# A change to a kernel

A Trainium2 kernel in Tile. Each change is traced through the code before it is run; then its result is given, and at the end why.

## The inputs

From the reference program:

~~~python
D_MODEL = 1024
BATCH = 1
SEQ = 512
DEPTH = 1
CHUNK = 64
EPS = 1e-6
LRU_WIDTH = D_MODEL
LRU_HEADS = 8
LRU_HEAD_DIM = LRU_WIDTH // LRU_HEADS
LRU_CONV = 4
LRU_C = 8.0
CONV_WIDTH = D_MODEL
CONV_GROUPS = 8
CONV_K = 3
N_BRANCHES = 2
IN_COLS = 2 * LRU_WIDTH + 3 * CONV_WIDTH + N_BRANCHES * D_MODEL
PEER_HEADS = 8
PEER_NKEYS = 128
PEER_N = PEER_NKEYS * PEER_NKEYS
PEER_DKEY = 256
PEER_HALF = PEER_DKEY // 2
PEER_TOPK = 16
PEER_BLOCK = 128
kernel_name = "hybrid_rglru_shortconv_peer"
_drawn_inputs = setup_inputs
def setup_inputs(seed: int = 0) -> dict:
    key = jax.random.key(seed)
    ks = jax.random.split(key, 20)
    f = jnp.float32
    L = DEPTH
    def nrm(k, shape, scale):
        return jax.random.normal(k, shape, f) * scale
    x = nrm(ks[0], (BATCH, SEQ, D_MODEL), 1.0)
    norm1_g = 1.0 + nrm(ks[1], (L, D_MODEL), 0.02)
    w_in = nrm(ks[2], (L, D_MODEL, IN_COLS), D_MODEL ** -0.5)
    conv_a_w = nrm(ks[3], (L, LRU_CONV, LRU_WIDTH), LRU_CONV ** -0.5)
    conv_a_b = nrm(ks[4], (L, LRU_WIDTH), 0.01)
    w_a = nrm(ks[5], (L, LRU_HEADS, LRU_HEAD_DIM, LRU_HEAD_DIM), LRU_HEAD_DIM ** -0.5)
    b_a = nrm(ks[6], (L, LRU_WIDTH), 0.01)
    w_x = nrm(ks[7], (L, LRU_HEADS, LRU_HEAD_DIM, LRU_HEAD_DIM), LRU_HEAD_DIM ** -0.5)
    b_x = nrm(ks[8], (L, LRU_WIDTH), 0.01)
    a_init = jax.random.uniform(ks[9], (L, LRU_WIDTH), f, 0.9, 0.999)
    sig = a_init ** (1.0 / LRU_C)
    lru_lambda = jnp.log(sig) - jnp.log1p(-sig)
    conv_b_w = nrm(ks[10], (L, CONV_K, CONV_WIDTH), CONV_K ** -0.5)
    w_out = nrm(ks[11], (L, D_MODEL, D_MODEL), D_MODEL ** -0.5)
    norm2_g = 1.0 + nrm(ks[12], (L, D_MODEL), 0.02)
    peer_wq = nrm(ks[13], (L, D_MODEL, PEER_HEADS * PEER_DKEY), D_MODEL ** -0.5)
    peer_subkeys = nrm(ks[14], (L, PEER_HEADS, 2, PEER_NKEYS, PEER_HALF), PEER_HALF ** -0.5)
    peer_u = nrm(ks[15], (L, PEER_N, D_MODEL), D_MODEL ** -0.5)
    peer_v = nrm(ks[16], (L, PEER_N, D_MODEL), PEER_HEADS ** -0.5)
    final_g = 1.0 + nrm(ks[17], (D_MODEL,), 0.02)
    return {"x": x, "norm1_g": norm1_g, "w_in": w_in, "conv_a_w": conv_a_w, "conv_a_b": conv_a_b,
            "w_a": w_a, "b_a": b_a, "w_x": w_x, "b_x": b_x, "lru_lambda": lru_lambda,
            "conv_b_w": conv_b_w, "w_out": w_out, "norm2_g": norm2_g, "peer_wq": peer_wq,
            "peer_subkeys": peer_subkeys, "peer_u": peer_u, "peer_v": peer_v, "final_g": final_g}
def setup_inputs(seed=0):
    import zlib
    import numpy as np
    out = dict(_drawn_inputs(seed))
    spreads = {}
    factors = {'b_a': 51.297, 'b_x': 38.198, 'final_g': 8.238}
    for name, (base, spread) in spreads.items():
        noise = np.random.default_rng([zlib.crc32(name.encode()), seed]).standard_normal(out[name].shape)
        drawn = base * np.exp(spread * noise) if base else spread * noise
        out[name] = __import__('jax').numpy.asarray(drawn.astype(out[name].dtype))
    for name, factor in factors.items():
        out[name] = (out[name] * factor).astype(out[name].dtype)
    return out
~~~

## The kernel

This version passes the check below.

~~~python
from contextlib import ExitStack, contextmanager
import concourse.bass as bass
import concourse.tile as tile
from concourse import mybir
from concourse.masks import make_identity
from concourse._compat import with_exitstack
F32 = mybir.dt.float32
F32R = mybir.dt.float32r
F16 = mybir.dt.float16
I32 = mybir.dt.int32
U32 = mybir.dt.uint32
AF = mybir.ActivationFunctionType
ALU = mybir.AluOpType
AX = mybir.AxisListType
P = 128
S = 512
D = 1024
KD = D // P
NTT = S // P
HEADS = 8
TOPK = 16
NKEY = 128
NDT = NTT - 1
TD = NDT * P
TG = TD - P
EPS = 1e-6
LRU_C = 8.0
GSC = 16384.0
NEG = -3.0e38
CROWS = [16 // (a + 1) for a in range(16)]
NC = sum(CROWS)
CGROUPS = [(0, 1, 16), (1, 1, 8), (2, 1, 5), (3, 1, 4), (4, 1, 3), (5, 3, 2), (8, 8, 1)]
OC = 8
AHEAD = 6
SPILL = 54
OB = 2
HST = (0,0,0)+(1,)*13+(1,2,2,2)
HB = (6, 6, 0)
HX = (14, 15, 16)
HPRE = 2
WARM = 0
PSEC = 0
WT0 = 2
WTN = 8
HPRO = 1
HPRO2 = 2
GSTEP = (1, 0, 0)
OPOOL = ()
SB = 3
RB = 6
DR = 3
GTAIL = 0.5
LATE = 2
GLEFT = 3
GR = 3
TWO = ("xa", "xc", "cv", "hh", "yb", "gga", "sma")
@with_exitstack
def tile_block(ctx: ExitStack, tc: tile.TileContext, x, w_in, vecs, w_ax, w_out, n2row, w_q, skT,
               uT, u_tab, v_tab, frow, out, dbg=None):
    nc = tc.nc
    sync, act, dve, pool, pe = nc.sync, nc.scalar, nc.vector, nc.gpsimd, nc.tensor
    const = ctx.enter_context(tc.tile_pool(name="const", bufs=1))
    strm = ctx.enter_context(tc.tile_pool(name="strm", bufs=1))
    ps = ctx.enter_context(tc.tile_pool(name="ps", bufs=1, space=bass.MemoryType.PSUM))
    dram = ctx.enter_context(tc.tile_pool(name="dram", bufs=1, space=bass.MemoryType.DRAM))
    def ps_a(name):
        return ps.tile([P, 512], F32, tag="a", name=name, bufs=2)
    def ps_b(name):
        return ps.tile([P, 512], F32, tag="b", name=name, bufs=6)
    ident = const.tile([P, P], F32, name="ident")
    make_identity(nc, ident)
    vec = const.tile([P, 13, KD], F32, name="vec")
    one = const.tile([P, 1], F32, name="one")
    dve.memset(one, 1.0)
    act.activation(one, one, AF.Sqrt)
    x2d = dram.tile([NTT, P, D], F32, name="x2d")
    @contextmanager
    def pinned():
        bb = nc.cur_bb.bb
        n0 = len(bb.instructions)
        yield
        last = {}
        for ins in bb.instructions[n0:]:
            e = ins.engine
            if e in last and e != mybir.EngineType.SP:
                tc.add_manual_dep(ins, last[e].name, mybir.DependencyInfo(
                    mybir.DependencyClass.NoSync, mybir.DependencyReason.DATA), reason="order")
            last[e] = ins
    def dump(name, ap):
        if dbg is not None and name in dbg:
            sync.dma_start(dbg[name], ap)
    def load(src, name, nsub=None):
        raw = strm.tile([P, D], F32, tag="raw", name=f"raw_{name}", bufs=RB)
        dst = raw if nsub is None else raw.rearrange("p (a b) -> p a b", a=nsub)
        sync.dma_start(dst, src)
        return raw
    def split(raw, name, lo_eng, pl=None):
        hi = (pl or strm).tile([P, D], F32R, tag="hi", name=f"hi_{name}", bufs=SB)
        lo = (pl or strm).tile([P, D], F32R, tag="lo", name=f"lo_{name}", bufs=SB)
        act.activation(hi, raw, AF.Copy)
        lo_eng.tensor_tensor(lo, raw, hi, op=ALU.subtract)
        return hi, lo
    def load_split(src, name, lo_eng, nsub=None):
        return split(load(src, name, nsub), name, lo_eng)
    def sumsq(src, dst, pl, name):
        junk = pl.tile([P, D], F32, tag="junk", name=f"nj_{name}", bufs=1)
        act.activation(junk[:, :src.shape[1]], src, AF.Square, accum_out=dst)
    def rstd_of(ss, pl, name):
        n = ss.shape[1]
        ms, y, w = [pl.tile([P, n], F32, tag=f"nst{n}{m}", name=f"nst{m}_{name}", bufs=2) for m in range(3)]
        dve.tensor_scalar(ms, ss, 1.0 / D, EPS, op0=ALU.mult, op1=ALU.add)
        act.activation(y, ms, AF.Sqrt)
        dve.reciprocal(y, y)
        dve.tensor_tensor(w, y, y, op=ALU.mult)
        dve.tensor_tensor(w, w, ms, op=ALU.mult)
        dve.tensor_scalar(w, w, -0.5, 1.5, op0=ALU.mult, op1=ALU.add)
        dve.tensor_tensor(y, y, w, op=ALU.mult)
        return y
    def turn(t, src, r, pts, pl, name):
        dg = pl.tile([P, P], F32, tag="dg", name=f"dg_{name}", bufs=NTT)
        dve.tensor_scalar(dg, ident, r, None, op0=ALU.mult)
        for k in range(KD):
            pe.matmul(pts[k][:, t * P:(t + 1) * P], src[:, k * P:(k + 1) * P], dg, start=True, stop=True)
    def turn_out(pts, g_row, hi, lo):
        for k in range(KD):
            g = vec[:, g_row, k:k + 1]
            act.activation(hi[:, k, :], pts[k], AF.Copy, scale=g)
            dve.scalar_tensor_tensor(lo[:, k, :], pts[k], g, hi[:, k, :], op0=ALU.mult, op1=ALU.subtract)
    def turn_ps(name):
        return [(ps_a if k < 2 else ps_b)(f"pt_{name}_{k}") for k in range(KD)]
    def mm3(pt, wh, wl, xh, xl, ks, start=True, stop=True):
        n = len(ks)
        for m, k in enumerate(ks):
            pe.matmul(pt, wh(k), xh(k), start=start and m == 0, stop=False)
            pe.matmul(pt, wh(k), xl(k), start=False, stop=False)
            pe.matmul(pt, wl(k), xh(k), start=False, stop=stop and m == n - 1)
    a1h = const.tile([P, KD, S], F32R, name="a1h")
    a1l = const.tile([P, KD, S], F32R, name="a1l")
    with ExitStack() as fctx:
        fp = fctx.enter_context(tc.tile_pool(name="fp", bufs=1))
        xs = []
        for t in range(NTT):
            xt = fp.tile([P, D], F32, name=f"x{t}")
            sync.dma_start(xt, x[t * P:(t + 1) * P, :])
            xs.append(xt)
        sync.dma_start(vec, vecs)
        sp = fp.tile([P, KD], F32, name="sp")
        def section(s, c):
            hi, lo = in0.pop() if in0 else load_split(w_in[s * KD + c], f"in{s}_{c}", pool if c * 7 + s < PSEC else dve)
            pt = ps_a(f"pin{s}_{c}") if s % 2 else ps_b(f"pin{s}_{c}")
            mm3(pt, lambda k: hi[:, k * P:(k + 1) * P], lambda k: lo[:, k * P:(k + 1) * P],
                lambda k: a1h[:, k, :], lambda k: a1l[:, k, :], range(KD))
            return pt
        ss1 = fp.tile([P, NTT], F32, name="ss1")
        pts = turn_ps("n1")
        with pinned():
            for n in range(WARM):
                pe.transpose(pts[n % 2][:, :P], ident, ident)
            for t in range(NTT):
                sumsq(xs[t], ss1[:, t:t + 1], fp, f"n1_{t}")
                turn(t, xs[t], rstd_of(ss1[:, t:t + 1], fp, f"n1_{t}"), pts, fp, f"n1_{t}")
            raw = load(w_in[0], "in0_0")
            in0 = [split(raw, "in0_0", dve)]
            turn_out(pts, 11, a1h, a1l)
            pin0 = section(0, 0)
            lam = vec[:, 7, :]
            ab = fp.tile([P, KD], F32, name="sp_ab")
            y = fp.tile([P, KD], F32, name="sp_y")
            z = fp.tile([P, KD], F32, name="sp_z")
            z2 = fp.tile([P, KD], F32, name="sp_z2")
            q = fp.tile([P, KD], F32, name="sp_q")
            act.activation(ab, lam, AF.Abs)
            act.activation(y, ab, AF.Exp, scale=-1.0)
            dve.tensor_scalar(z, y, 2.0, None, op0=ALU.add)
            dve.reciprocal(z, z)
            dve.tensor_tensor(z, z, y, op=ALU.mult)
            dve.tensor_tensor(z2, z, z, op=ALU.mult)
            dve.tensor_scalar(q, z2, 1.0 / 19, 1.0 / 17, op0=ALU.mult, op1=ALU.add)
            for m in (15, 13, 11, 9, 7, 5, 3, 1):
                dve.tensor_tensor(q, q, z2, op=ALU.mult)
                dve.tensor_scalar(q, q, 1.0 / m, None, op0=ALU.add)
            dve.tensor_tensor(q, q, z, op=ALU.mult)
            dve.tensor_scalar(ab, lam, -1.0, 0.0, op0=ALU.mult, op1=ALU.max)
            dve.scalar_tensor_tensor(sp, q, 2.0, ab, op0=ALU.mult, op1=ALU.add)
            dve.tensor_scalar(sp, sp, LRU_C / 2.0, None, op0=ALU.mult)
        ml = fp.tile([P, KD, S], F32R, name="ml")
        mh = fp.tile([P, KD, S], F32R, tag="mh", name="mh", bufs=1)
        def tmp(name, shape=None, dt=F32):
            tag = name.split("_")[0]
            return fp.tile(shape or [P, S], dt, tag=tag, name=name, bufs=2 if tag in TWO else 1)
        def v(row, c):
            return vec[:, row, c:c + 1]
        for c in range(KD):
            pxa = section(0, c) if c else pin0
            xa = tmp(f"xa_{c}", [P, S + 3])
            dve.memset(xa[:, 0:3], 0.0)
            act.activation(xa[:, 3:], pxa, AF.Copy)
            xc = tmp(f"xc_{c}")
            dve.tensor_scalar(xc, xa[:, 0:S], v(0, c), v(4, c), op0=ALU.mult, op1=ALU.add)
            for j in range(1, 4):
                dve.scalar_tensor_tensor(xc, xa[:, j:j + S], v(j, c), xc, op0=ALU.mult, op1=ALU.add)
            xch = tmp(f"xch_{c}", dt=F32R)
            xcl = tmp(f"xcl_{c}", dt=F32R)
            act.activation(xch, xc, AF.Copy)
            dve.tensor_tensor(xcl, xc, xch, op=ALU.subtract)
            wax = tmp(f"wax_{c}", [P, 2, P])
            sync.dma_start(wax, w_ax[c])
            waxh = tmp(f"waxh_{c}", [P, 2, P], F32R)
            waxl = tmp(f"waxl_{c}", [P, 2, P], F32R)
            act.activation(waxh, wax, AF.Copy)
            dve.tensor_tensor(waxl, wax, waxh, op=ALU.subtract)
            pga = section(1, c)
            gga = tmp(f"gga_{c}")
            act.activation(gga, pga, AF.Gelu_apprx_tanh)
            pcb = section(4, c)
            cbs = tmp(f"cbs_{c}")
            act.activation(cbs, pcb, AF.Copy)
            pgt = []
            for g in range(2):
                pt = ps_b(f"pgt{g}_{c}")
                mm3(pt, lambda k: waxh[:, g, :], lambda k: waxl[:, g, :],
                    lambda k: xch, lambda k: xcl, [0])
                pgt.append(pt)
            rg = tmp(f"rg_{c}")
            ig = tmp(f"ig_{c}")
            act.activation(rg, pgt[0], AF.Sigmoid, bias=v(5, c))
            act.activation(ig, pgt[1], AF.Sigmoid, bias=v(6, c))
            th = tmp(f"th_{c}")
            act.activation(th, rg, AF.Tanh, scale=sp[:, c:c + 1])
            sq = tmp(f"sq_{c}")
            act.activation(sq, th, AF.Sqrt)
            rc = tmp(f"rc_{c}")
            dve.tensor_scalar(rc, th, 1.0, None, op0=ALU.add)
            dve.reciprocal(rc, rc)
            aa = tmp(f"aa_{c}")
            dve.tensor_scalar(aa, th, -1.0, 1.0, op0=ALU.mult, op1=ALU.add)
            dve.tensor_tensor(aa, aa, rc, op=ALU.mult)
            dve.scalar_tensor_tensor(sq, sq, 2.0, rc, op0=ALU.mult, op1=ALU.mult)
            dve.tensor_tensor(ig, ig, xc, op=ALU.mult)
            dve.tensor_tensor(sq, sq, ig, op=ALU.mult)
            hh = tmp(f"hh_{c}")
            dve.tensor_tensor_scan(hh, aa, sq, initial=0.0, op0=ALU.mult, op1=ALU.add)
            dve.tensor_tensor(hh, hh, gga, op=ALU.mult)
            pvb = section(2, c)
            cv = tmp(f"cv_{c}", [P, S + 2])
            dve.memset(cv[:, 0:2], 0.0)
            dve.tensor_tensor(cv[:, 2:], pvb, cbs, op=ALU.mult)
            yb = tmp(f"yb_{c}")
            dve.tensor_scalar(yb, cv[:, 0:S], v(8, c), None, op0=ALU.mult)
            for j in range(1, 3):
                dve.scalar_tensor_tensor(yb, cv[:, j:j + S], v(8 + j, c), yb, op0=ALU.mult, op1=ALU.add)
            pbb = section(3, c)
            dve.tensor_tensor(yb, pbb, yb, op=ALU.mult)
            pma = section(5, c)
            sma = tmp(f"sma_{c}")
            act.activation(sma, pma, AF.Sigmoid)
            pmb = section(6, c)
            smb = tmp(f"smb_{c}")
            act.activation(smb, pmb, AF.Sigmoid)
            dve.tensor_tensor(hh, hh, sma, op=ALU.mult)
            dve.tensor_tensor(yb, yb, smb, op=ALU.mult)
            dve.tensor_tensor(hh, hh, yb, op=ALU.add)
            act.activation(mh[:, c, :], hh, AF.Copy)
            dve.tensor_tensor(ml[:, c, :], hh, mh[:, c, :], op=ALU.subtract)
        ss2 = fp.tile([P, 2, NTT], F32, name="ss2")
        t0 = const.tile([P, D], F32, name="t0")
        n2b = fp.tile([P, D], F32, name="n2b")
        sync.dma_start(n2b, n2row.partition_broadcast(P))
        def out_mm(pt, w, kp, t):
            hi, lo = w
            mm3(pt, lambda k: mh[:, k, t * P:(t + 1) * P], lambda k: ml[:, k, t * P:(t + 1) * P],
                lambda k: hi[:, (k % 2) * 512:(k % 2 + 1) * 512], lambda k: lo[:, (k % 2) * 512:(k % 2 + 1) * 512],
                [2 * kp, 2 * kp + 1], start=kp == 0, stop=kp == 3)
        def out_add(pt, h, t):
            sl = slice(h * 512, (h + 1) * 512)
            dve.tensor_tensor(xs[t][:, sl], pt, xs[t][:, sl], op=ALU.add)
            sumsq(xs[t][:, sl], ss2[:, h, t:t + 1], fp, f"n2_{h}_{t}")
        for h in range(2):
            pts = [ps_b(f"po{h}_{t}") for t in range(NTT)]
            held = []
            for kp in range(4):
                src = w_out[kp * 256:(kp + 1) * 256, h * 512:(h + 1) * 512].rearrange("(a p) d -> p a d", p=P)
                w = load_split(src, f"out{h}_{kp}", dve, nsub=2)
                if h == 1 and kp >= 2:
                    held.append((kp, w))
                    continue
                for t in range(NTT):
                    out_mm(pts[t], w, kp, t)
            for t in range(NTT):
                for kp, w in held:
                    out_mm(pts[t], w, kp, t)
                out_add(pts[t], h, t)
            if h == 0:
                act.activation(one, ss2[:, 0, 0:1], AF.Sqrt)
        pts = turn_ps("n2")
        for t in range(NTT):
            dve.tensor_tensor(ss2[:, 0, t:t + 1], ss2[:, 0, t:t + 1], ss2[:, 1, t:t + 1], op=ALU.add)
            r = rstd_of(ss2[:, 0, t:t + 1], fp, f"n2_{t}")
            turn(t, xs[t], r, pts, fp, f"n2_{t}")
            if t == 0:
                dve.scalar_tensor_tensor(t0, xs[0], r, n2b, op0=ALU.mult, op1=ALU.mult)
        turn_out(pts, 12, a1h, a1l)
        for t in range(NTT):
            act.dma_start(x2d[t], xs[t])
            dump(f"x2_{t}", xs[t])
    gp = ctx.enter_context(tc.tile_pool(name="gp", bufs=1))
    eall = gp.tile([P, NTT, P], F32, name="eall")
    gall = gp.tile([P, NTT, P], F32, name="gall")
    ei0 = gp.tile([P, P], I32, name="ei0")
    w0 = gp.tile([P, P], F32, name="w0")
    d0 = gp.tile([P, P], F32, name="d0")
    ha = ctx.enter_context(tc.tile_pool(name="ha", bufs=1))
    gidx = {}
    rpool = [(gp, GR)]
    gcnt = [0]
    def gather(tab, n, name):
        ix = gidx.get(name, ei0[:, n:n + 1])
        rp, nb = rpool[gcnt[0] % len(rpool)]
        gcnt[0] += 1
        rows = rp.tile([P, D], F32, tag="rows", name=name, bufs=nb)
        ins = pool.indirect_dma_start(out=rows, out_offset=None, in_=tab,
                                in_offset=bass.IndirectOffsetOnAxis(ap=ix, axis=0))
        tc.keep_in_program_order(ins)
        return rows
    dq = []
    def gather_u(n):
        rows = gather(u_tab, n, f"ru{n}")
        dq.append(lambda: dve.scalar_tensor_tensor(rows, rows, 1.0, t0, op0=ALU.mult, op1=ALU.mult,
                                                   accum_out=d0[:, n:n + 1]))
    def drain(left):
        while len(dq) > left:
            dq.pop(0)()
    def gather_w(h):
        hs = slice(h * TOPK, (h + 1) * TOPK)
        act.activation(w0[:, hs], d0[:, hs], AF.Gelu_apprx_tanh)
        dve.tensor_tensor(w0[:, hs], w0[:, hs], gall[:, 0, hs], op=ALU.mult)
    def gather_v(n):
        rows = gather(v_tab, n, f"rv{n}")
        dq.append(lambda: dve.scalar_tensor_tensor(acc0, rows, w0[:, n:n + 1], acc0, op0=ALU.mult, op1=ALU.add))
    hg = {}
    hn = 0
    def h_tile(i, lo_eng):
        hi, lo = load_split(uT[i], f"u{i}", lo_eng)
        h_act(i, h_mm(i, hi, lo))
    def h_mm(i, hi, lo):
        pt = ps_a(f"ph{i}")
        mm3(pt[:, :TD], lambda k: hi[:, k * P:(k + 1) * P], lambda k: lo[:, k * P:(k + 1) * P],
            lambda k: a1h[:, k, P:], lambda k: a1l[:, k, P:], range(KD))
        return pt
    def h_act(i, pt):
        g = ha.tile([P, TD], F32, tag="hg", name=f"hg{i}", bufs=AHEAD)
        act.activation(g, pt[:, :TD], AF.Gelu_apprx_tanh)
        if i >= NKEY - SPILL:
            act.dma_start(hd[i - (NKEY - SPILL)], g)
        else:
            hg[i] = g
    def h_get(i):
        if i not in hg:
            hg[i] = ha.tile([P, TD], F32, tag="hg", name=f"hr{i}", bufs=AHEAD)
            sync.dma_start(hg[i], hd[i - (NKEY - SPILL)])
        return hg[i]
    hd = dram.tile([max(SPILL, 1), P, TD], F32, name="hd")
    hord = list(range(NKEY - SPILL, NKEY)) + list(range(NKEY - SPILL))
    nlag = SPILL + AHEAD
    gd = dram.tile([P, P, TG], F32, name="gd")
    pend = []
    def flush():
        while pend:
            h_act(*pend.pop(0))
    def h_load():
        nonlocal hn
        if hn < nlag:
            raws.append((hord[hn], load(uT[hord[hn]], f"u{hord[hn]}")))
            hn += 1
    def h_split(pl=None):
        here = sum(1 for e in nxt if e[2] is None)
        if here < 3 - (pl is not None):
            pl = None
        elif pl is None or len(nxt) - here >= 3:
            return
        if raws:
            i, raw = raws.pop(0)
            nxt.append((i, split(raw, f"u{i}", pool, pl), pl))
    def h_run():
        if nxt:
            i, (hi, lo), _ = nxt.pop(0)
            pend.append((i, h_mm(i, hi, lo)))
    raws, nxt = [], []
    def h_turn(n):
        for _ in range(n):
            if len(raws) < 2:
                h_load()
            h_run()
            h_split()
            flush()
    order = pinned()
    order.__enter__()
    with ExitStack() as qctx:
        qp = qctx.enter_context(tc.tile_pool(name="qp", bufs=1))
        ic = qp.tile([P, NC, TOPK], F16, name="ic")
        pool.iota(ic, pattern=[[1, NC], [0, TOPK]], base=0, channel_multiplier=0, allow_small_or_imprecise_dtypes=True)
        def top16(items, w, nm):
            mrs = []
            for vals, idx, src in items:
                dve.max(vals[:, 0:8], src)
            for vals, idx, src in items:
                dve.max_index(idx[:, 0:8], vals[:, 0:8], src)
            for n, (vals, idx, src) in enumerate(items):
                mr = qp.tile([P, P], F32, tag="mr", name=f"mr_{nm}_{n}", bufs=NTT)
                dve.match_replace(out=mr[:, :w], in_to_replace=vals[:, 0:8], in_values=src, imm_value=NEG)
                mrs.append(mr)
            for mr, (vals, idx, src) in zip(mrs, items):
                dve.max(vals[:, 8:16], mr[:, :w])
            for mr, (vals, idx, src) in zip(mrs, items):
                dve.max_index(idx[:, 8:16], vals[:, 8:16], mr[:, :w])
        def cand(dst, a, b, eng):
            c0 = 0
            for (r0, nr, w) in CGROUPS:
                o = dst[:, :, c0:c0 + nr * w].rearrange("p t (r w) -> p t r w", r=nr)
                i0 = a[:, :, r0:r0 + nr].unsqueeze(3).to_broadcast([P, NTT, nr, w])
                i1 = b[:, :, 0:w].unsqueeze(2).to_broadcast([P, NTT, nr, w])
                eng.tensor_tensor(o, i0, i1, op=ALU.add)
                c0 += nr * w
        skh = qp.tile([P, 2 * HEADS, NKEY], F32R, name="skh")
        skl = qp.tile([P, 2 * HEADS, NKEY], F32R, name="skl")
        NM = 2 * HEADS
        qraw, qsp, pqs, qhl, pcs = {}, {}, {}, {}, {}
        hv = {}
        def q_load(m):
            if m < NM:
                qraw[m] = load(w_q[m], f"q{m}")
        def q_split(m):
            if m < NM:
                qsp[m] = split(qraw[m], f"q{m}", dve if m == 0 else pool, qp if m > 1 else None)
        def q_mm(m):
            hi, lo = qsp.pop(m)
            pqs[m] = ps_a(f"pq{m}")
            mm3(pqs[m], lambda k: hi[:, k * P:(k + 1) * P], lambda k: lo[:, k * P:(k + 1) * P],
                lambda k: a1h[:, k, :], lambda k: a1l[:, k, :], range(KD))
        def q_hl(m):
            qh = qp.tile([P, S], F32R, tag="qh", name=f"qh{m}", bufs=2)
            ql = qp.tile([P, S], F32R, tag="ql", name=f"ql{m}", bufs=2)
            act.activation(qh, pqs[m], AF.Copy)
            dve.tensor_tensor(ql, pqs[m], qh, op=ALU.subtract)
            qhl[m] = (qh, ql)
        def sc_mm(m):
            qh, ql = qhl.pop(m)
            psc = ps_b(f"psc{m}")
            mm3(psc, lambda k: skh[:, m, :], lambda k: skl[:, m, :], lambda k: qh, lambda k: ql, [0])
            scs = qp.tile([P, S], F32, tag="scs", name=f"scs{m}", bufs=2)
            act.activation(scs, psc, AF.Copy)
            pcs[m] = scs
        def sc_tr(m):
            scs = pcs[m]
            pcs[m] = ps_b(f"pc{m}")
            for t in range(NTT):
                pe.transpose(pcs[m][:, t * P:(t + 1) * P], scs[:, t * P:(t + 1) * P], ident)
        def sc_top(m):
            h, p2 = divmod(m, 2)
            if p2 == 0:
                hv[h] = dict(
                    st=qp.tile([P, 2, NTT, TOPK], F32, tag="st", name=f"st{h}", bufs=2),
                    si=qp.tile([P, 2, NTT, TOPK], U32, tag="si", name=f"si{h}", bufs=2))
            pc = pcs.pop(m)
            top16([(hv[h]["st"][:, p2, t, :], hv[h]["si"][:, p2, t, :], pc[:, t * P:(t + 1) * P])
                   for t in range(NTT)], P, f"s{m}")
        def head_cand(h):
            v_ = hv[h]
            st, si = v_["st"], v_["si"]
            sf = qp.tile([P, 2, NTT, TOPK], F32, tag="sf", name=f"sf{h}", bufs=2)
            dve.tensor_copy(sf, si)
            dve.tensor_scalar(sf[:, 0], sf[:, 0], float(NKEY), None, op0=ALU.mult)
            cv = qp.tile([P, NTT, NC], F32, tag="cv", name=f"cv{h}", bufs=2)
            ce = v_["ce"] = qp.tile([P, NTT, NC], F32, tag="ce", name=f"ce{h}", bufs=3)
            cand(cv, st[:, 0], st[:, 1], dve)
            cand(ce, sf[:, 0], sf[:, 1], pool)
            be = v_["be"] = qp.tile([P, NTT, TOPK], F32, tag="be", name=f"be{h}", bufs=3)
            po = qp.tile([P, NTT, TOPK], U32, tag="po", name=f"po{h}", bufs=2)
            pf = v_["pf"] = qp.tile([P, NTT, TOPK], F16, tag="pf", name=f"pf{h}", bufs=2)
            top16([(be[:, t, :], po[:, t, :], cv[:, t, :]) for t in range(NTT)], NC, f"c{h}")
            dve.tensor_copy(pf, po)
            dve.tensor_tensor(gall[:, :, h * TOPK:(h + 1) * TOPK], be, be[:, :, 0:1].to_broadcast([P, NTT, TOPK]),
                              op=ALU.subtract)
        def head_eq(h):
            v_ = hv[h]
            v_["ev"] = []
            for t in range(NTT):
                eq = qp.tile([P, NC, TOPK], F16, tag="eq", name=f"eq{h}_{t}", bufs=3)
                ev = qp.tile([P, NC, TOPK], F32, tag="ev", name=f"ev{h}_{t}", bufs=7)
                dve.tensor_tensor(eq, ic, v_["pf"][:, t, :].unsqueeze(1).to_broadcast([P, NC, TOPK]), op=ALU.is_equal)
                v_["ev"].append((eq, ev))
        def head_mul(h, ts, eng=None):
            for t in ts:
                eq, ev = hv[h]["ev"][t]
                (eng or pool).tensor_tensor(ev, eq, hv[h]["ce"][:, t, :].unsqueeze(2).to_broadcast([P, NC, TOPK]), op=ALU.mult)
        def gates():
            gv = gall.rearrange("p t (h k) -> p (t h) k", h=HEADS)
            sm = qp.tile([P, NTT * HEADS], F32, name="sm")
            act.activation(gall, gall, AF.Exp)
            dve.tensor_reduce(sm, gv, op=ALU.add, axis=AX.X)
            dve.reciprocal(sm, sm)
            dve.tensor_tensor(gv, gv, sm.unsqueeze(2).to_broadcast([P, NTT * HEADS, TOPK]), op=ALU.mult)
        def head_sum(h):
            v_ = hv.pop(h)
            hs = slice(h * TOPK, (h + 1) * TOPK)
            for t in (1, 2, 3, 0):
                dve.tensor_reduce(eall[:, t, hs], v_["ev"][t][1].rearrange("p c k -> p k c"), op=ALU.add, axis=AX.X)
            dve.tensor_copy(ei0[:, hs], eall[:, 0, hs])
        q_load(0)
        q_load(1)
        q_split(0)
        q_split(1)
        for m in range(2):
            raw = load(skT[:, m * HEADS:(m + 1) * HEADS, :], f"sk{m}", nsub=HEADS)
            rv = raw.rearrange("p (a b) -> p a b", a=HEADS)
            msl = slice(m * HEADS, (m + 1) * HEADS)
            act.activation(skh[:, msl, :], rv, AF.Copy)
            dve.tensor_tensor(skl[:, msl, :], rv, skh[:, msl, :], op=ALU.subtract)
        q_load(2)
        for s_ in range(NM + 4):
            q_load(s_ + 3)
            q_split(s_ + 2)
            if s_ == 1:
                for _ in range(HPRE):
                    h_load()
                    h_split()
            if s_ < NM:
                q_mm(s_)
            if 0 <= s_ - 1 < NM:
                sc_mm(s_ - 1)
            if 0 <= s_ - 2 < NM:
                sc_top(s_ - 2)
            h, odd = divmod(s_ - 3, 2)
            if odd == 0:
                if 0 <= h < HEADS:
                    head_cand(h)
                if 0 <= h - 1 < HEADS - 1:
                    head_mul(h - 1, (2, 3))
                if h == HEADS:
                    gates()
                    head_sum(h - 1)
            else:
                if h == HEADS - 1:
                    head_sum(h - 1)
                    head_eq(h)
                    head_mul(h, (1, 0))
                    head_mul(h, (2, 3), dve)
                else:
                    if 0 <= h < HEADS:
                        head_eq(h)
                        head_mul(h, (0, 1))
                    if 0 <= h - 1 < HEADS - 1:
                        head_sum(h - 1)
            if s_ < NM:
                q_hl(s_)
            if s_ in HX:
                while len(raws) < 2:
                    h_load()
                h_split(qp)
            h_turn(HST[s_])
            if 0 <= s_ - 1 < NM:
                sc_tr(s_ - 1)
    dump("eall", eall)
    dump("gall", gall)
    gsched = []
    for h in range(HEADS):
        for n in range(h * TOPK, (h + 1) * TOPK):
            gsched.append((gather_u, n))
        if h > 0:
            gsched.append((gather_w, h - 1))
            for n in range((h - 1) * TOPK, h * TOPK):
                gsched.append((gather_v, n))
    gsched.append((gather_w, HEADS - 1))
    for n in range((HEADS - 1) * TOPK, HEADS * TOPK):
        gsched.append((gather_v, n))
    gpos = [0]
    def gather_release(n, i):
        names, p = [], gpos[0]
        while len(names) < n and p < len(gsched):
            f, a = gsched[p]
            if f is not gather_w:
                names.append(("ru" if f is gather_u else "rv") + str(a))
            p += 1
        if names:
            t = dp.tile([P, 4], I32, tag="eix", name=f"eix{i}", bufs=4)
            for m, nm in enumerate(names):
                c = int(nm[2:])
                tc.keep_in_program_order(act.activation(t[:, m:m + 1], eall[:, 0, c:c + 1], AF.Copy))
                gidx[nm] = t[:, m:m + 1]
    def gather_steps(n, left=0):
        while n > 0 and gpos[0] < len(gsched):
            f, a = gsched[gpos[0]]
            f(a)
            drain(left)
            gpos[0] += 1
            if f is not gather_w:
                n -= 1
    sp = ctx.enter_context(tc.tile_pool(name="sp", bufs=1))
    with ExitStack() as gctx:
        op = gctx.enter_context(tc.tile_pool(name="op", bufs=1))
        io = op.tile([P, P, OC], F16, name="io")
        pool.iota(io, pattern=[[1, P], [0, OC]], base=0, channel_multiplier=0, allow_small_or_imprecise_dtypes=True)
        if True:
            h_turn(HPRO)
            pte = ps_b("pte")
            ptg = ps_b("ptg")
            for t in range(NDT):
                pe.transpose(pte[:, t * P:(t + 1) * P], eall[:, 1 + t, :], ident)
                pe.transpose(ptg[:, t * P:(t + 1) * P], gall[:, 1 + t, :], ident)
            ei = op.tile([P, TD], I32, name="ei")
            e2 = op.tile([P, TD], I32, name="e2")
            i16 = op.tile([P, TD], F16, name="i16")
            j16 = op.tile([P, TD], F16, name="j16")
            gs = op.tile([P, TD], F32, name="gs")
            g1 = op.tile([P, TD], F16, name="g1")
            g2 = op.tile([P, TD], F16, name="g2")
            dve.tensor_copy(ei, pte[:, :TD])
            dve.tensor_scalar(e2, ei, 7, None, op0=ALU.arith_shift_right)
            dve.tensor_copy(i16, e2)
            dve.tensor_scalar(e2, ei, NKEY - 1, None, op0=ALU.bitwise_and)
            dve.tensor_copy(j16, e2)
            dve.tensor_scalar(gs, ptg[:, :TD], GSC, None, op0=ALU.mult)
            dve.tensor_copy(g1, gs)
            dve.tensor_tensor(g2, gs, g1, op=ALU.subtract)
            h_turn(HPRO2)
            for t_ in range(NDT):
                stg = sp.tile([P, P, P], F32, tag="stg", name=f"stg{t_}", bufs=1)
                for s_ in range(P // OC):
                    sub = t_ * (P // OC) + s_
                    ts = slice(sub * OC, (sub + 1) * OC)
                    def bc(tl):
                        return tl[:, ts].unsqueeze(1).to_broadcast([P, P, OC])
                    oj, oi, o1, o2 = [op.tile([P, P, OC], F16, tag=n, name=f"{n}_{sub}", bufs=OB)
                                      for n in ("oj", "oi", "o1", "o2")]
                    dve.tensor_tensor(oi, io, bc(i16), op=ALU.is_equal)
                    dve.tensor_tensor(oj, io, bc(j16), op=ALU.is_equal)
                    (pool if sub % 4 in OPOOL else dve).tensor_tensor(o1, oi, bc(g1), op=ALU.mult)
                    dve.tensor_tensor(o2, oi, bc(g2), op=ALU.mult)
                    for q4 in range(OC // 4):
                        pg = ps_b(f"pg{sub}_{q4}")
                        for t in range(4):
                            o = pg[:, t * P:(t + 1) * P]
                            pe.matmul(o, oj[:, :, q4 * 4 + t], o1[:, :, q4 * 4 + t], start=True, stop=False)
                            pe.matmul(o, oj[:, :, q4 * 4 + t], o2[:, :, q4 * 4 + t], start=False, stop=True)
                        tt = s_ * OC + q4 * 4
                        act.activation(stg[:, :, tt:tt + 4], pg.rearrange("p (t i) -> p i t", t=4), AF.Copy)
                    if s_ % 2 == 0:
                        for _ in range(2 if s_ >= 8 else 1):
                            if len(raws) < RB:
                                h_load()
                        flush()
                        h_split()
                    if s_ % 2 == 1:
                        h_run()
                        gather_steps(GSTEP[(sub // 2) % len(GSTEP)], 2)
                if t_ < NDT - 1:
                    for q4 in range(4):
                        sl = slice(q4 * 32, (q4 + 1) * 32)
                        sync.dma_start(gd[sl, :, t_ * P:(t_ + 1) * P].rearrange("i j t -> j i t"), stg[:, sl, :])
                for m in range(HB[t_]):
                    if len(raws) < RB:
                        h_load()
                    flush()
                    h_split()
                    h_run()
            while nxt or raws:
                flush()
                h_split()
                h_run()
            drain(0)
            flush()
    order.__exit__(None, None, None)
    dp = ctx.enter_context(tc.tile_pool(name="dp", bufs=1))
    rpool.append((dp, DR))
    acc0 = dp.tile([P, D], F32, name="acc0")
    dve.memset(acc0, 0.0)
    accs = [[ps_b(f"acc{t}_{h}") for h in range(2)] for t in range(NDT)]
    gdone = sum(1 for f, _ in gsched[:gpos[0]] if f is not gather_w)
    ng = 2 * P - gdone
    wts = [WT0 if i < WTN else 2 if i < NKEY - nlag else GTAIL if i < NKEY - 4 else 0 for i in range(NKEY)]
    pace, done = [], 0
    for i in range(NKEY):
        want = -(-ng * sum(wts[:i + 1]) // sum(wts))
        pace.append(int(want) - done)
        done = int(want)
    x2s = []
    ssf = dp.tile([P, NTT, 2], F32, name="ssf")
    ssg = dp.tile([P, NTT], F32, name="ssg")
    def finish(t):
        x2 = x2s[t]
        for h in range(2):
            hsl = slice(h * 512, (h + 1) * 512)
            if t == 0:
                dve.tensor_tensor(x2[:, hsl], x2[:, hsl], acc0[:, hsl], op=ALU.add)
            else:
                dve.scalar_tensor_tensor(x2[:, hsl], accs[t - 1][h], 1.0 / GSC, x2[:, hsl],
                                         op0=ALU.mult, op1=ALU.add)
            act.activation(x2s[-1][:, hsl], x2[:, hsl], AF.Square, accum_out=ssf[:, t, h:h + 1])
        dve.tensor_tensor(ssg[:, t:t + 1], ssf[:, t, 0:1], ssf[:, t, 1:2], op=ALU.add)
        r = rstd_of(ssg[:, t:t + 1], dp, f"nf_{t}")
        for h in range(2):
            hsl = slice(h * 512, (h + 1) * 512)
            dve.scalar_tensor_tensor(x2[:, hsl], x2[:, hsl], r, fgb[:, hsl], op0=ALU.mult, op1=ALU.mult)
            sync.dma_start(out[t * P:(t + 1) * P, hsl], x2[:, hsl])
    def v_mm(i, t, hi, lo, wh, wl):
        ts = slice(t * P, (t + 1) * P)
        first, last = i == 0, i == NKEY - 1
        for h in range(2):
            hsl = slice(h * 512, (h + 1) * 512)
            pe.matmul(accs[t][h], wh[:, ts], hi[:, hsl], start=first, stop=False)
            pe.matmul(accs[t][h], wh[:, ts], lo[:, hsl], start=False, stop=False)
        for h in range(2):
            hsl = slice(h * 512, (h + 1) * 512)
            pe.matmul(accs[t][h], wl[:, ts], hi[:, hsl], start=False, stop=last)
    late = []
    vr = {}
    fgb = None
    for i in range(NKEY):
        raw = vr.pop(i) if i in vr else load(v_tab[i * P:(i + 1) * P, :], f"v{i}")
        hi, lo = split(raw, f"v{i}", dve)
        gt = dp.tile([P, TG], F32, tag="gt", name=f"gt{i}", bufs=4)
        sync.dma_start(gt, gd[i])
        wf = dp.tile([P, TD], F32, tag="wf", name=f"wf{i}", bufs=2)
        wh = dp.tile([P, TD], F32R, tag="wh", name=f"wh{i}", bufs=3)
        wl = dp.tile([P, TD], F32R, tag="wl", name=f"wl{i}", bufs=3)
        hv_ = h_get(i)
        dve.tensor_tensor(wf[:, :TG], gt, hv_[:, :TG], op=ALU.mult)
        dve.tensor_tensor(wf[:, TG:], stg[:, i, :], hv_[:, TG:], op=ALU.mult)
        act.activation(wh, wf, AF.Copy)
        dve.tensor_tensor(wl, wf, wh, op=ALU.subtract)
        if i < NKEY - LATE:
            for t in range(NDT):
                v_mm(i, t, hi, lo, wh, wl)
        else:
            late.append((hi, lo, wh, wl))
        if hn < NKEY:
            h_tile(hord[hn], dve)
            hn += 1
        gather_release(pace[i], i)
        gather_steps(pace[i], GLEFT)
        if i == NKEY - LATE - 1:
            for j in range(i + 1, NKEY):
                vr[j] = load(v_tab[j * P:(j + 1) * P, :], f"v{j}")
            x2s.extend(load(x2d[t], f"x2s{t}") for t in range(NTT))
            fgb = dp.tile([P, D], F32, tag="rows", name="fgb", bufs=DR)
            sync.dma_start(fgb, frow.partition_broadcast(P))
            x2s.append(dp.tile([P, D], F32, tag="rows", name="junk", bufs=DR))
            drain(0)
            finish(0)
    for t in range(NDT):
        for m, a in enumerate(late):
            v_mm(NKEY - LATE + m, t, *a)
        finish(t + 1)
def _layout(inp):
    import numpy as np
    a = {k: np.asarray(v) for k, v in inp.items()}
    c = np.ascontiguousarray
    vecs = np.concatenate([a["conv_a_w"][0], a["conv_a_b"], a["b_a"], a["b_x"], a["lru_lambda"],
                           a["conv_b_w"][0], a["norm1_g"], a["norm2_g"]], axis=0)
    return {
        "x": c(a["x"][0]),
        "w_in": c(a["w_in"][0].reshape(KD, P, 56, P).transpose(2, 1, 0, 3)).reshape(56, P, D),
        "vecs": c(vecs.reshape(13, KD, P).transpose(2, 0, 1)),
        "w_ax": c(np.stack([a["w_a"][0], a["w_x"][0]], axis=2)),
        "w_out": c(a["w_out"][0]),
        "n2row": c(a["norm2_g"]),
        "w_q": c(a["peer_wq"][0].reshape(KD, P, 16, P).transpose(2, 1, 0, 3)).reshape(16, P, D),
        "skT": c(a["peer_subkeys"][0].reshape(16, NKEY, P).transpose(2, 0, 1)),
        "uT": c(a["peer_u"][0].reshape(NKEY, P, KD, P).transpose(0, 3, 2, 1)).reshape(NKEY, P, D),
        "u_tab": c(a["peer_u"][0]),
        "v_tab": c(a["peer_v"][0]),
        "frow": c(a["final_g"].reshape(1, D)),
    }
_INS = ["x", "w_in", "vecs", "w_ax", "w_out", "n2row", "w_q", "skT", "uT", "u_tab", "v_tab", "frow"]
def kernel(**inputs):
    import concourse.bacc as _bacc
    import concourse.tile as _tile
    from concourse import mybir as _mybir
    from concourse.bass_utils import run_bass_kernel_spmd as _run
    nc = _bacc.Bacc("TRN2", target_bir_lowering=False, num_devices=1)
    lay = _layout(inputs)
    arrays, args = {}, []
    for name in _INS:
        arrays[f"in_{name}_dram"] = lay[name]
        args.append(nc.dram_tensor(f"in_{name}_dram", lay[name].shape, _mybir.dt.from_np(lay[name].dtype),
                                   kind="ExternalInput").ap())
    args.append(nc.dram_tensor("out_0_dram", (S, D), F32, kind="ExternalOutput").ap())
    with _tile.TileContext(nc) as tc:
        tile_block(tc, *args)
    r = _run(nc, [arrays], core_ids=[0])
    return r.results[0]["out_0_dram"].reshape(1, S, D)
~~~

## The check

Each version is built for the chip and then run in the instruction-level simulator with its race detector on. The run must end, and the outputs must be finite and agree with the reference within bounds. A version can fail by a data race, a semaphore race, a deadlock, NaN or inf, wrong values, a read of memory that it has not written, or a refusal by the build. The simulator fills memory that was never written with NaN and refuses most reads of bytes that still belong to an earlier tile. Tile gives a tile its slot at its first write; tiles of one tag take their slots in the order in which the code first writes them, while other ready work may be reordered; a deadlock over slots is found when the kernel is built. The race detector takes semaphore waits and drains, with what follows from them, as order. Queue order serves between TensorE's matmuls and transposes, except in the row-tile case below; on another engine it does not order a compute instruction's write after an earlier compute instruction's read, whatever the distance. It also counts as data races, when nothing orders them, two engines on one PSUM bank and 32-partition quadrant, reads included; two matmuls from different row tiles of one tiling mode into one bank and quadrant; and two Pool instructions in which different Q7 cores both read or both write the same 16 partitions, the cores being counted from each operand's start partition. A wait on an engine's compute instruction covers its earlier compute instructions. Most reads of SBUF or PSUM bytes last written under another tensor's name are refused, padding included.

## Change 1, to the kernel above

~~~diff
--- before.py
+++ after.py
@@ -38,8 +38,7 @@
 HB = (6, 6, 0)
 HX = (14, 15, 16)
 HPRE = 2
-WARM = 0
-PSEC = 0
+WARM = 28
 WT0 = 2
 WTN = 8
 HPRO = 1
@@ -105,14 +104,15 @@
     def sumsq(src, dst, pl, name):
         junk = pl.tile([P, D], F32, tag="junk", name=f"nj_{name}", bufs=1)
         act.activation(junk[:, :src.shape[1]], src, AF.Square, accum_out=dst)
-    def rstd_of(ss, pl, name):
+    def rstd_of(ss, pl, name, mid=None):
         n = ss.shape[1]
         ms, y, w = [pl.tile([P, n], F32, tag=f"nst{n}{m}", name=f"nst{m}_{name}", bufs=2) for m in range(3)]
         dve.tensor_scalar(ms, ss, 1.0 / D, EPS, op0=ALU.mult, op1=ALU.add)
         act.activation(y, ms, AF.Sqrt)
+        if mid is not None:
+            mid()
         dve.reciprocal(y, y)
-        dve.tensor_tensor(w, y, y, op=ALU.mult)
-        dve.tensor_tensor(w, w, ms, op=ALU.mult)
+        dve.scalar_tensor_tensor(w, y, ms, y, op0=ALU.mult, op1=ALU.mult)
         dve.tensor_scalar(w, w, -0.5, 1.5, op0=ALU.mult, op1=ALU.add)
         dve.tensor_tensor(y, y, w, op=ALU.mult)
         return y
@@ -146,11 +146,23 @@
         sync.dma_start(vec, vecs)
         sp = fp.tile([P, KD], F32, name="sp")
         def section(s, c):
-            hi, lo = in0.pop() if in0 else load_split(w_in[s * KD + c], f"in{s}_{c}", pool if c * 7 + s < PSEC else dve)
+            hi, lo = ins.pop((s, c)) if (s, c) in ins else load_split(w_in[s * KD + c], f"in{s}_{c}", dve)
             pt = ps_a(f"pin{s}_{c}") if s % 2 else ps_b(f"pin{s}_{c}")
             mm3(pt, lambda k: hi[:, k * P:(k + 1) * P], lambda k: lo[:, k * P:(k + 1) * P],
                 lambda k: a1h[:, k, :], lambda k: a1l[:, k, :], range(KD))
             return pt
+        def tmp(name, shape=None, dt=F32):
+            tag = name.split("_")[0]
+            return fp.tile(shape or [P, S], dt, tag=tag, name=name, bufs=2 if tag in TWO else 1)
+        def wax_split(c):
+            wax = tmp(f"wax_{c}", [P, 2, P])
+            sync.dma_start(wax, w_ax[c])
+            waxh = tmp(f"waxh_{c}", [P, 2, P], F32R)
+            waxl = tmp(f"waxl_{c}", [P, 2, P], F32R)
+            act.activation(waxh, wax, AF.Copy)
+            dve.tensor_tensor(waxl, wax, waxh, op=ALU.subtract)
+            return waxh, waxl
+        ins = {}
         ss1 = fp.tile([P, NTT], F32, name="ss1")
         pts = turn_ps("n1")
         with pinned():
@@ -159,10 +171,13 @@
             for t in range(NTT):
                 sumsq(xs[t], ss1[:, t:t + 1], fp, f"n1_{t}")
                 turn(t, xs[t], rstd_of(ss1[:, t:t + 1], fp, f"n1_{t}"), pts, fp, f"n1_{t}")
-            raw = load(w_in[0], "in0_0")
-            in0 = [split(raw, "in0_0", dve)]
+            raws = [load(w_in[s_ * KD], f"in{s_}_0") for s_ in (0, 1, 4)]
+            ins[0, 0] = split(raws[0], "in0_0", dve)
+            ins[1, 0] = split(raws[1], "in1_0", pool)
             turn_out(pts, 11, a1h, a1l)
             pin0 = section(0, 0)
+            wax0 = wax_split(0)
+            ins[4, 0] = split(raws[2], "in4_0", dve)
             lam = vec[:, 7, :]
             ab = fp.tile([P, KD], F32, name="sp_ab")
             y = fp.tile([P, KD], F32, name="sp_y")
@@ -185,9 +200,6 @@
             dve.tensor_scalar(sp, sp, LRU_C / 2.0, None, op0=ALU.mult)
         ml = fp.tile([P, KD, S], F32R, name="ml")
         mh = fp.tile([P, KD, S], F32R, tag="mh", name="mh", bufs=1)
-        def tmp(name, shape=None, dt=F32):
-            tag = name.split("_")[0]
-            return fp.tile(shape or [P, S], dt, tag=tag, name=name, bufs=2 if tag in TWO else 1)
         def v(row, c):
             return vec[:, row, c:c + 1]
         for c in range(KD):
@@ -203,12 +215,7 @@
             xcl = tmp(f"xcl_{c}", dt=F32R)
             act.activation(xch, xc, AF.Copy)
             dve.tensor_tensor(xcl, xc, xch, op=ALU.subtract)
-            wax = tmp(f"wax_{c}", [P, 2, P])
-            sync.dma_start(wax, w_ax[c])
-            waxh = tmp(f"waxh_{c}", [P, 2, P], F32R)
-            waxl = tmp(f"waxl_{c}", [P, 2, P], F32R)
-            act.activation(waxh, wax, AF.Copy)
-            dve.tensor_tensor(waxl, wax, waxh, op=ALU.subtract)
+            waxh, waxl = wax_split(c) if c else wax0
             pga = section(1, c)
             gga = tmp(f"gga_{c}")
             act.activation(gga, pga, AF.Gelu_apprx_tanh)
@@ -286,20 +293,37 @@
                     continue
                 for t in range(NTT):
                     out_mm(pts[t], w, kp, t)
+            if h == 0:
+                for t in range(NTT):
+                    out_add(pts[t], h, t)
+                act.activation(one, ss2[:, 0, 0:1], AF.Sqrt)
+        xhs = {}
+        def norm2(t):
+            out_add(pts[t], 1, t)
+            dve.tensor_tensor(ss2[:, 0, t:t + 1], ss2[:, 0, t:t + 1], ss2[:, 1, t:t + 1], op=ALU.add)
+            r = rstd_of(ss2[:, 0, t:t + 1], fp, f"n2_{t}")
+            xhs[t] = [tmp(f"{('xc', 'hh', 'yb', 'gga')[t]}_n2{h}") for h in range(2)]
+            dve.tensor_scalar(xhs[t][0], xs[t][:, :512], r, None, op0=ALU.mult)
+            act.activation(xhs[t][1], xs[t][:, 512:], AF.Copy, scale=r)
+        def flip2(t):
+            for k in range(KD):
+                pe.transpose(pt2[k][:, t * P:(t + 1) * P], xhs[t][k // 4][:, (k % 4) * P:(k % 4 + 1) * P], ident)
+        with pinned():
             for t in range(NTT):
                 for kp, w in held:
                     out_mm(pts[t], w, kp, t)
-                out_add(pts[t], h, t)
-            if h == 0:
-                act.activation(one, ss2[:, 0, 0:1], AF.Sqrt)
-        pts = turn_ps("n2")
-        for t in range(NTT):
-            dve.tensor_tensor(ss2[:, 0, t:t + 1], ss2[:, 0, t:t + 1], ss2[:, 1, t:t + 1], op=ALU.add)
-            r = rstd_of(ss2[:, 0, t:t + 1], fp, f"n2_{t}")
-            turn(t, xs[t], r, pts, fp, f"n2_{t}")
-            if t == 0:
-                dve.scalar_tensor_tensor(t0, xs[0], r, n2b, op0=ALU.mult, op1=ALU.mult)
-        turn_out(pts, 12, a1h, a1l)
+                norm2(t)
+                if t == 2:
+                    pt2 = [(ps_a if k < 2 else ps_b)(f"pt_n2_{k}") for k in range(KD)]
+                    flip2(0)
+            for t in range(1, NTT):
+                flip2(t)
+            for k in range(KD):
+                g = vec[:, 12, k:k + 1]
+                act.activation(a1h[:, k, :], pt2[k], AF.Copy, scale=g)
+                dve.scalar_tensor_tensor(a1l[:, k, :], pt2[k], g, a1h[:, k, :], op0=ALU.mult, op1=ALU.subtract)
+        for h in range(2):
+            pool.tensor_tensor(t0[:, h * 512:(h + 1) * 512], xhs[0][h], n2b[:, h * 512:(h + 1) * 512], op=ALU.mult)
         for t in range(NTT):
             act.dma_start(x2d[t], xs[t])
             dump(f"x2_{t}", xs[t])
@@ -421,10 +445,9 @@
                 i1 = b[:, :, 0:w].unsqueeze(2).to_broadcast([P, NTT, nr, w])
                 eng.tensor_tensor(o, i0, i1, op=ALU.add)
                 c0 += nr * w
-        skh = qp.tile([P, 2 * HEADS, NKEY], F32R, name="skh")
-        skl = qp.tile([P, 2 * HEADS, NKEY], F32R, name="skl")
+        sks = qp.tile([P, 2 * HEADS, NKEY], F32, name="sks")
         NM = 2 * HEADS
-        qraw, qsp, pqs, qhl, pcs = {}, {}, {}, {}, {}
+        qraw, qsp, pqs, qsb, pcs = {}, {}, {}, {}, {}
         hv = {}
         def q_load(m):
             if m < NM:
@@ -437,24 +460,15 @@
             pqs[m] = ps_a(f"pq{m}")
             mm3(pqs[m], lambda k: hi[:, k * P:(k + 1) * P], lambda k: lo[:, k * P:(k + 1) * P],
                 lambda k: a1h[:, k, :], lambda k: a1l[:, k, :], range(KD))
-        def q_hl(m):
-            qh = qp.tile([P, S], F32R, tag="qh", name=f"qh{m}", bufs=2)
-            ql = qp.tile([P, S], F32R, tag="ql", name=f"ql{m}", bufs=2)
-            act.activation(qh, pqs[m], AF.Copy)
-            dve.tensor_tensor(ql, pqs[m], qh, op=ALU.subtract)
-            qhl[m] = (qh, ql)
+        def q_out(m):
+            qs = qp.tile([P, S], F32, tag="qs", name=f"qs{m}", bufs=2)
+            act.activation(qs, pqs.pop(m), AF.Copy)
+            qsb[m] = qs
         def sc_mm(m):
-            qh, ql = qhl.pop(m)
-            psc = ps_b(f"psc{m}")
-            mm3(psc, lambda k: skh[:, m, :], lambda k: skl[:, m, :], lambda k: qh, lambda k: ql, [0])
-            scs = qp.tile([P, S], F32, tag="scs", name=f"scs{m}", bufs=2)
-            act.activation(scs, psc, AF.Copy)
-            pcs[m] = scs
-        def sc_tr(m):
-            scs = pcs[m]
+            qs = qsb.pop(m)
             pcs[m] = ps_b(f"pc{m}")
             for t in range(NTT):
-                pe.transpose(pcs[m][:, t * P:(t + 1) * P], scs[:, t * P:(t + 1) * P], ident)
+                pe.matmul(pcs[m][:, t * P:(t + 1) * P], qs[:, t * P:(t + 1) * P], sks[:, m, :], start=True, stop=True)
         def sc_top(m):
             h, p2 = divmod(m, 2)
             if p2 == 0:
@@ -510,12 +524,7 @@
         q_load(1)
         q_split(0)
         q_split(1)
-        for m in range(2):
-            raw = load(skT[:, m * HEADS:(m + 1) * HEADS, :], f"sk{m}", nsub=HEADS)
-            rv = raw.rearrange("p (a b) -> p a b", a=HEADS)
-            msl = slice(m * HEADS, (m + 1) * HEADS)
-            act.activation(skh[:, msl, :], rv, AF.Copy)
-            dve.tensor_tensor(skl[:, msl, :], rv, skh[:, msl, :], op=ALU.subtract)
+        sync.dma_start(sks, skT)
         q_load(2)
         for s_ in range(NM + 4):
             q_load(s_ + 3)
@@ -552,14 +561,12 @@
                     if 0 <= h - 1 < HEADS - 1:
                         head_sum(h - 1)
             if s_ < NM:
-                q_hl(s_)
+                q_out(s_)
             if s_ in HX:
                 while len(raws) < 2:
                     h_load()
                 h_split(qp)
             h_turn(HST[s_])
-            if 0 <= s_ - 1 < NM:
-                sc_tr(s_ - 1)
     dump("eall", eall)
     dump("gall", gall)
     gsched = []
~~~

### Trace

1. The hunks in order:
   - Constants: `WARM = 28`, `PSEC` removed.
   - `rstd_of`: gains `mid`; two products become one `scalar_tensor_tensor`. Tags `nst1{m}`.
   - `section`: takes pre-split weights from the dict `ins`; `tmp` moves up; `wax_split` is new. Tags hi, lo, wax, waxh, waxl.
   - Norm1 block: three `w_in` tiles loaded and split early (one subtraction on Pool), plus `wax0`. Tags raw (6), hi/lo (3).
   - Second half of the output projection: `norm2(t)`, `flip2(t)`, and a `pinned()` block. Tags a (2 PSUM banks), b (6 PSUM banks), xc, hh, yb, gga.
   - `t0`: now written by Pool from `xhs[0]` and `n2b`.
   - Scores: `sks` in fp32 replaces `skh`/`skl`; `q_out` replaces `q_hl`; `sc_mm` writes token-major scores directly and `sc_tr` goes.

2. WARM. `pe.transpose(pts[n % 2][:, :P], ident, ident)` runs 28 times into pts[0] and pts[1], which are the two "a" banks. `ident` is written by `make_identity` beforehand. Later `turn` writes the same columns with `start=True, stop=True`, so the warm data is overwritten before `turn_out` reads it. Both writers are TensorE with full 128-row operands, hence one row tile. This closes. `PSEC` had its only use in `section`, and that line changed with it.

3. `rstd_of`. `dve.scalar_tensor_tensor(w, y, ms, y, ...)` needs `ms` as a [P, 1] scalar. Callers pass `ss1[:, t:t + 1]`, `ss2[:, 0, t:t + 1]` and `ssg[:, t:t + 1]`, so n = 1 each time. The value is y*ms*y, the same product as before in another order. `mid` is never passed. This closes.

4. The early splits. Do three held pairs exhaust hi/lo with `SB = 3`? First writes are in0_0, in1_0, in4_0: three slots. `section(0, 0)` consumes in0_0 inside the block. At c = 0 the loop uses `pin0`, then `section(1, 0)` and `section(4, 0)` pop their entries, then `section(2, 0)` loads a fourth tile, which takes the slot of in0_0, whose readers were traced earlier. Three raw tiles fit into RB = 6. The Pool subtraction reads and writes SBUF only. `section(0, 0)` takes a "b" bank once `turn_out` has read one of the norm1 tiles, and `turn_out` precedes it. `wax_split(0)` writes single-slot tags before any other user. The name `ins` inside `pinned` is local to that function, and `raws` is rebound to `[]` before `h_load` runs. No fault here.

5. Projection, h = 0. `pts` are po0_0..po0_3 in tag "b". For h = 0 nothing is held, all four kp steps run, and the four `out_add` calls follow. These release their banks normally.

6. Projection, h = 1. For kp = 0 and 1, `out_mm(pts[t], w, kp, t)` runs for t = 0..3, so po1_0, po1_1, po1_2 and po1_3 all get their first write there and each owns one "b" bank. kp = 2 and 3 go into `held` with two hi/lo pairs, and 2 of 3 slots suffices. After this, 4 of 6 "b" banks are taken, and the accumulation into all four is unfinished.

7. The pinned block by hand:
   - t = 0: held matmuls into po1_0, then `norm2(0)`; its `out_add` reads po1_0, which can then be released.
   - t = 1: the same for po1_1.
   - t = 2: the same for po1_2, and then `if t == 2:` creates `pt2` and calls `flip2(0)`.
   - t = 3: only now held matmuls into po1_3 and `norm2(3)`.

   `flip2(0)` loops k = 0..7 and writes every `pt2[k]` for the first time. k = 0, 1 take tag "a" (2 banks). k = 2..7 take six tiles of tag "b".

8. Question: are six "b" banks obtainable at that point? Two were free (or will be once po0 tiles are released), and po1_0, po1_1, po1_2 return three. That makes 5, which serve k = 2..6. The transpose for k = 7 needs the sixth bank, owned by po1_3. po1_3 is released only after all its accessors, which include the held kp = 2 and 3 matmuls and the `out_add(pts[3], 1, 3)` read.

9. Could the t = 3 matmuls run ahead of that transpose? `pinned()` walks the instructions of the block and, for each engine except SP, calls `tc.add_manual_dep(ins, last[e].name, ...)` from each instruction to its predecessor on that engine. On TensorE the po1_3 held matmuls therefore depend on the last transpose of `flip2(0)`, namely k = 7. That transpose waits for the bank of po1_3. The cycle is: pt_n2_7 needs the release of po1_3; the release needs the held matmuls; the held matmuls come after pt_n2_7's first write.

10. Is there any other place for pt_n2_7? `ps_b` gives `bufs=6`, `ps_a` gives `bufs=2`; these are already all 8 banks of PSUM, which the Trainium skill's PSUM page gives as 8 banks of 2 KiB per partition. A [P, 512] fp32 tile fills one. Nine live tiles (eight pt2 and po1_3) cannot fit. Could po1_3 get its slot after pt2 instead? No: its kp = 0 matmul is traced before, and tiles of one tag are first written in code order. The cycle holds on every schedule.

11. Remaining places. `xhs` uses tags xc, hh, yb, gga, all in `TWO`, two tiles each for two slots, whose previous tiles end in the c loop. The transposes have fp32 input, fp32 `ident` and fp32 PSUM output. In the `t0` write, Pool reads `xhs[0]` and `n2b`, both SBUF, and `t0` is written in full by two halves. The scale `r` is a [P, 1] operand.

12. Scores. `matmul(pcs[m][:, tP..], qs[:, tP..], sks[:, m, :])` computes qs.T @ sks, which is token by key: the layout that the removed transposes produced, as `sc_top` slices it. Both operands are fp32 in SBUF. `sks` is loaded whole by `sync.dma_start(sks, skT)`, shapes [128, 16, 128] on both sides. Storage falls: 16 KiB of skh/skl becomes 8 KiB, and qh, ql and scs at 2 slots each become qs alone. `pqs.pop(m)` in `q_out` follows `q_mm(m)` in the same trip, and `sc_mm(s_ - 1)` uses `qsb` in the next trip. These close.

13. Weighing. No operand in the diff looks illegal, and no race or unwritten read was found. The one fault is the bank cycle of steps 7 to 10: eight `pt2` tiles demanded while po1_3 is mid-accumulation and pinned behind them. It does not depend on timing, and a slot cycle surfaces while the kernel is built. The forecast is a deadlock found at scheduling.

Verdict before the run: it deadlocks (chance of passing: 3 in 100).

### Result

The version deadlocked.

~~~text
DeadlockException: Deadlock detected!
Tile hi_q1_2957 (needed by I-2959, InstActivation from kernel.py::99) is waiting for a slot of tag 'hi' of pool 'strm' (bufs=3); all of that tag's slots are held by hi_out1_2_2741, hi_out1_3_2747, hi_q0_2953.
Tile raw_q5_3047 (needed by I-3048, InstDMACopy from kernel.py::94) is waiting for a slot of tag 'raw' of pool 'strm' (bufs=6); all of that tag's slots are held by raw_q1_2951, raw_q2_2962, raw_q3_2964, raw_q4_2997, raw_u74_3003, raw_u75_3009.
Tile pt_n2_7_2845 (needed by I-2853, InstMatmult from kernel.py::310) is waiting for a slot of tag 'b' of pool 'ps' (bufs=6); all of that tag's slots are held by po1_3_2678, pt_n2_2_2840, pt_n2_3_2841, pt_n2_4_2842, pt_n2_5_2843, pt_n2_6_2844.
If the tiles on a line above must be live at the same time, raise bufs= for their tag or give some of them another tag.
  line 795, in kernel: with _tile.TileContext(nc) as tc:
~~~

## Trying a fix

Steps 7 to 10 found this fault. The third tile line matches: pt_n2_7 waits on tag b, whose six slots are po1_3 and pt_n2_2 to pt_n2_6. The repair must trace the last held matmuls and `norm2(3)` before `flip2(0)`; the PSUM banks allow no larger `bufs=`.

~~~diff
--- before.py
+++ after.py
@@ -314,5 +314,5 @@
                     out_mm(pts[t], w, kp, t)
                 norm2(t)
-                if t == 2:
+                if t == NTT - 1:
                     pt2 = [(ps_a if k < 2 else ps_b)(f"pt_n2_{k}") for k in range(KD)]
                     flip2(0)
~~~

With `t == NTT - 1`, the po1_3 matmuls precede every transpose in the TensorE chain, and `out_add(pts[3], 1, 3)` waits for none of them. All four po1 banks can be released, giving pt2 its six b slots and two a slots. The held hi/lo pairs then free theirs for q1. The patch adds no storage. The remaining risk is a hidden fault in the fp32 scores or later scheduling; none shows in the code. Chance of passing: 87 in 100.

The patched version passed the check.

The run confirms that po1_3 can be released before `pt2` needs its banks; it does not test the other hunks alone, and the patched version was not run on a chip. The patch cures the fault. It gives up the placing of `flip2(0)` ahead of the t = 3 held matmuls on TensorE. "The repair must trace" is too strong: delaying only the k = 7 transpose past those matmuls would also break the cycle.

## Why change 1 failed

Tile gives a slot at the first write, as The check states, and frees it after the last access, which the message fits. Under `pinned()`, TensorE instructions keep traced order, so a first write must not precede the matmuls that finish the tile holding its slot. Before the change, `turn_ps("n2")` and its `turn` calls came after all four `out_add` calls of h = 1, outside any pinned block, so no pinned write of the norm2 tiles stood ahead of those matmuls.

On a chip. The build stops while the instructions are being ordered, so no program exists and nothing reaches a chip.

The trace in hindsight. Steps 7 to 9 decided it and hold: the count of "b" banks at `flip2(0)`, and the `pinned()` order that keeps the t = 3 matmuls behind the k = 7 transpose. The first run bears out the cycle, and the patched version passed once that order was reversed. Steps 2 to 5, 11 and 12 closed the other hunks; the patched version leaves those lines alone, which supports their closing in the simulator, though no run tested one of them alone. The trace did not foresee the blocked hi and raw tags, which needed no separate repair.

To carry over. When a phase is moved inside an instruction-ordered block so that it overlaps the end of an earlier one, count live tiles per tag, in SBUF as in PSUM, at the first write of each new tile, including tiles whose last accesses are pinned later.
